# A change to a kernel

A Trainium2 kernel in raw Bass. Each change is traced through the code before it is run; then its result is given, and at the end why.

## The inputs

From the reference program:

~~~python
D_MODEL = 1024
BATCH = 1
SEQ = 128
DEPTH = 2
DEC_BATCH = 1
DEC_SEQ = 1024
PAST_LEN = 128
GRID_W = 64
N_EVEN = (DEPTH + 1) // 2
N_ODD = DEPTH // 2
EPS = 1e-6
W_A = D_MODEL
H_A = 8
BW_A = W_A // H_A
CONV_W = 4
LRU_C = 8.0
W_B = D_MODEL
G_B = 8
GW_B = W_B // G_B
IN_E = 2 * W_A + 2 * W_B
OUT_E = W_A + W_B
H_C = 8
DK_C = D_MODEL // H_C
DV_C = 2 * D_MODEL // H_C
QK_C = H_C * DK_C
W_C = H_C * DV_C
IN_O = 2 * QK_C + 3 * W_C + 4 * H_C
CHUNK = 128
kernel_name = 'hybrid_rglru_fourier_mlstm_step'
_drawn_inputs = setup_inputs
def setup_inputs(seed: int = 0) -> dict:
    key = jax.random.key(seed)
    ks = jax.random.split(key, 32)
    f32 = jnp.float32
    def nrm(k, shape, s):
        return jax.random.normal(k, shape, f32) * s
    u = jax.random.uniform(ks[0], (N_EVEN, 2, W_A), f32, 0.9, 0.999)
    a = u ** (1.0 / LRU_C)
    lru_lambda = jnp.log(a) - jnp.log1p(-a)
    b_if = jnp.concatenate([nrm(ks[1], (N_ODD, 2, 1, H_C), 0.1),
                            3.0 + 3.0 * jax.random.uniform(ks[2], (N_ODD, 2, 1, H_C), f32)], axis=2)
    return {
        'x_prompt': nrm(ks[3], (BATCH, SEQ, D_MODEL), 1.0),
        'x_sample': nrm(ks[4], (DEC_BATCH, DEC_SEQ, D_MODEL), 1.0),
        'c': nrm(ks[5], (DEC_BATCH, D_MODEL), 1.0),
        'state_lru': nrm(ks[6], (DEC_BATCH, N_EVEN, 2, W_A), 0.5),
        'state_mlstm_C': nrm(ks[7], (DEC_BATCH, N_ODD, 2, H_C, DK_C, DV_C), 0.05),
        'state_mlstm_n': nrm(ks[8], (DEC_BATCH, N_ODD, 2, H_C, DK_C), 0.5),
        'state_mlstm_m': jax.random.uniform(ks[9], (DEC_BATCH, N_ODD, 2, H_C), f32, 0.0, 2.0),
        'c_ctx': nrm(ks[10], (D_MODEL,), 1.0),
        'w_mod': nrm(ks[11], (DEPTH, D_MODEL, 3 * D_MODEL), 0.5 * D_MODEL ** -0.5),
        'b_mod': nrm(ks[12], (DEPTH, 3 * D_MODEL), 0.02),
        'g_pre': 1.0 + nrm(ks[13], (DEPTH, D_MODEL), 0.02),
        'g_post': 1.0 + nrm(ks[14], (DEPTH, D_MODEL), 0.02),
        'w_in_e': nrm(ks[15], (N_EVEN, D_MODEL, IN_E), D_MODEL ** -0.5),
        'conv_w': nrm(ks[16], (N_EVEN, CONV_W, W_A), CONV_W ** -0.5),
        'conv_b': nrm(ks[17], (N_EVEN, W_A), 0.02),
        'w_rg': nrm(ks[18], (N_EVEN, 2, H_A, BW_A, BW_A), BW_A ** -0.5),
        'b_rg': nrm(ks[19], (N_EVEN, 2, W_A), 0.02),
        'w_ig': nrm(ks[20], (N_EVEN, 2, H_A, BW_A, BW_A), BW_A ** -0.5),
        'b_ig': nrm(ks[21], (N_EVEN, 2, W_A), 0.02),
        'lru_lambda': lru_lambda,
        'w_four': nrm(ks[22], (N_EVEN, G_B, GW_B, GW_B), GW_B ** -0.5),
        'b_four': nrm(ks[23], (N_EVEN, W_B), 0.02),
        'w_out_e': nrm(ks[24], (N_EVEN, OUT_E, D_MODEL), OUT_E ** -0.5),
        'w_in_o': nrm(ks[25], (N_ODD, D_MODEL, IN_O), D_MODEL ** -0.5),
        'b_if': b_if,
        'w_out_o': nrm(ks[26], (N_ODD, W_C, D_MODEL), W_C ** -0.5),
    }
def setup_inputs(seed=0):
    import zlib
    import numpy as np
    out = dict(_drawn_inputs(seed))
    spreads = {}
    factors = {'state_mlstm_C': 8.0,
     'state_mlstm_n': 2.807,
     'state_mlstm_m': 4.761,
     'b_rg': 8.0,
     'b_ig': 6.779,
     'b_four': 6.792}
    for name, (base, spread) in spreads.items():
        noise = np.random.default_rng([zlib.crc32(name.encode()), seed]).standard_normal(out[name].shape)
        drawn = base * np.exp(spread * noise) if base else spread * noise
        out[name] = __import__('jax').numpy.asarray(drawn.astype(out[name].dtype))
    for name, factor in factors.items():
        out[name] = (out[name] * factor).astype(out[name].dtype)
    return out
~~~

## The kernel

This version passes the check below. Parts that the changes do not touch are left out, as marked.

~~~python
import numpy as np
import concourse.bass as bass
from concourse import mybir
F32, F32R = mybir.dt.float32, mybir.dt.float32r
ALU = mybir.AluOpType
ACT = mybir.ActivationFunctionType
ds = bass.ds
P = 128
D = 1024
KC = D // P
NCTX, NLAT = 128, 1024
T = NCTX + NLAT
NT = T // P
NJ, JW = 3, T // 3
H = 8
EPS = 1e-6
GAP = 3
TP = T + GAP
JP = TP // 3
# ... lines 20 to 23 left out
    def __init__(self, eng, sem, base=0):
        self.eng, self.sem, self.base, self.n = eng, sem, base, 0
# ... lines 26 to 29 left out
def build(nc, a, out):
    sem = nc.alloc_semaphore
    bottom = [(nc.sbuf_base + 31) // 32 * 32]
    def sb(name, shape, dt=F32, at=None):
        at = bottom if at is None else at
        t = nc.alloc_sbuf_tensor_at(name, list(shape), dt, offset=at[0])
        at[0] += (int(np.prod(shape[1:])) * 4 + 31) // 32 * 32
        assert at[0] <= nc.sbuf_usable_end, (name, at[0])
        return t
# ... lines 39 to 55 left out
    LAM = sb("lru_lambda", [P, 2, KC])
# ... lines 57 to 63 left out
    PS = nc.alloc_psum_tensor("psum_groups", [P, 2, 3, 512], F32)
# ... lines 65 to 74 left out
    def w_split_hi(act, pair, slot):
# ... lines 76 to 78 left out
        act.activation(WHI[:, slot, :], WRAW[:, slot, :], ACT.Copy).then_inc(w_hi, 1)
    def w_split_lo(dve, pair, slot):
        dve.wait_ge(w_hi, pair * 2 + slot + 1)
        dve.tensor_tensor(WLO[:, slot, :], WRAW[:, slot, :], WHI[:, slot, :].bitcast(F32), ALU.subtract).then_inc(w_lo, 1)
    def in_tile(w, col):
        return w.rearrange("(k p) n -> p k n", p=P)[:, :, ds(col, P)]
    def project(pe, pair, slot, group, hi, lo, k0=0, start=True, stop=True, ready=None, middle=None):
        pe.wait_ge(w_lo, pair * 2 + slot + 1)
        for k in range(KC):
# ... lines 88 to 91 left out
            for m, (w, h) in enumerate(((WHI, hi), (WHI, lo), (WLO, hi))):
# ... lines 93 to 101 left out
    def project_group(pe, pair, slot, bank, g, hi, lo, k0=0, start=True, stop=True, ready=None, middle=None):
        pe.wait_ge(w_lo, pair * 2 + slot + 1)
        for k in range(KC):
# ... lines 105 to 108 left out
            for m, (w, h) in enumerate(((WHI, hi), (WHI, lo), (WLO, hi))):
# ... lines 110 to 124 left out
    def modulate(eng, out, x, l, k, c):
        return eng.activation(out, x, ACT.Identity, scale=AM[:, l, k, c:c + 1], bias=SH[:, l, k, c:c + 1])
# ... lines 127 to 130 left out
    def setup():
# ... lines 132 to 136 left out
        TMP = sb("norm_tmp", [P, 2, T], at=list(z))
# ... lines 138 to 207 left out
        def on_scalar(act):
# ... lines 209 to 212 left out
            def x_copy(t):
                act.wait_ge(x_turned, t + 1)
                act.activation(XT[:, :, t * P:(t + 1) * P],
                               PS[:, 1, 0:2, :].rearrange("p b (k n) -> p (b k) n", n=P), ACT.Copy).then_inc(xT_act, 1)
# ... lines 217 to 222 left out
            act.activation(VT[:], PX[:, 1, 0:96], ACT.Copy).then_inc(vec_ready, 1)
            act.wait_ge(vec_ready, 1)
            act.activation(SC[:].rearrange("p c k -> p (c k)"), VT[:, 0:16], ACT.Tanh, scale=0.5).then_inc(cond_tanh, 1)
# ... lines 226 to 242 left out
            act.activation(STD[:], SSQ[:], ACT.Sqrt, scale=1.0 / D, bias=EPSB[:]).then_inc(x_std, 1)
            act.wait_ge(vec_turned, 2)
            turned = PX[:, 1, P:2 * P]
            act.activation(PRM[:, :, TAP:TAP + 5], turned[:, 0:40].rearrange("p (c k) -> p k c", c=5), ACT.Copy)
            for col, at in ((HBR, 40), (HBI, 56), (H0, 72)):
                act.activation(PRM[:, :, col:col + 6:5], turned[:, at:at + 16].rearrange("p (d k) -> p k d", d=2), ACT.Copy)
            act.activation(LAM[:], turned[:, 88:104].rearrange("p (d k) -> p d k", d=2), ACT.Copy).then_inc(prm_in, 1)
            w_split_hi(act, 0, 0)
            act.wait_ge(wm_used, KC)
            act.activation(MR[:], PX[:, 0, :], ACT.Copy).then_inc(mod_rows, 1)
            act.wait_ge(mod_ready, 1)
            for k in range(KC):
                act.wait_ge(normed, k + 1)
                if k >= 2:
                    act.wait_ge(h_lo, k - 1)
                if k % 2 == 0:
                    for t0, t1, c in SEGS:
                        modulate(act, TMP[:, 0, t0:t1], XN[:, k, t0:t1], 0, k, c).then_inc(modulated, 1)
                act.wait_ge(modulated, 2 * (k + 1))
                act.activation(HHI[:, k, :], TMP[:, k % 2, :], ACT.Copy).then_inc(h_hi, 1)
        def on_vector(dve):
            ch = Chain(dve, dve_chain)
            dve.wait_ge(cond_tanh, 1)
            ch.link(dve.scalar_tensor_tensor(SC[:], SC[:], 1.0, VT[:, 0:16].rearrange("p (c k) -> p c k", c=2),
                                             ALU.add, ALU.mult))
            ch.link(dve.tensor_scalar(SC[:], SC[:], 0.5, None, ALU.mult))
            dve.wait_ge(zero_ready, 1)
            dve.tensor_copy(SCP[:, :, 0:2], SC[:].rearrange("p c k -> p k c")).then_inc(cond_ready, 1)
            for t in range(0, NT, 2):
                dve.wait_ge(x_turned, t + 1)
                dve.tensor_copy(XT[:, :, t * P:(t + 1) * P],
                                PS[:, 0, 0:2, :].rearrange("p b (k n) -> p (b k) n", n=P)).then_inc(xT_dve, 1)
            dve.wait_ge(x_std, 1)
            dve.reciprocal(STD[:], STD[:]).then_inc(x_rstd, 1)
            dve.wait_ge(x_spread, 1)
            dve.wait_ge(xT_act, 4)
            dve.wait_ge(xT_dve, 5)
            for k in range(KC):
                dve.tensor_tensor(by_bank(XN[:, k, :]), by_bank(XT[:, k, :]), PS[:, 1, :, 0:JW], ALU.mult).then_inc(normed, 1)
            w_split_lo(dve, 0, 0)
            dve.wait_ge(mod_turned, 1)
            mod = PX[:, 1, :].rearrange("p (b j r) -> p j b r", b=4, j=4)[:, :, :, 0:2]
            ch.link(dve.tensor_tensor(MD[:].rearrange("p (j b) c -> p j b c", b=4), mod,
                                      BM[:, 0, 0:16].rearrange("p (j b) -> p j b", b=4).unsqueeze(3).to_broadcast([P, 4, 4, 2]),
                                      ALU.add))
            dve.tensor_copy(SH[:, 0], MD[:, 0:8, :])
            ch.link(dve.tensor_scalar(AM[:, 0], MD[:, 8:16, :], 1.0, None, ALU.add))
            dve.tensor_tensor(AM[:, 0], AM[:, 0], GN[:, 0, 0, :].unsqueeze(2).to_broadcast([P, 8, 2]),
                              ALU.mult).then_inc(mod_ready, 1)
            dve.wait_ge(mod_ready, 1)
            for k in range(KC):
                if k % 2 == 0:
                    if k:
                        dve.wait_ge(h_lo, k)
                    dve.wait_ge(modulated, 2 * (k + 1))
                    for t0, t1, c in SEGS:
                        dve.tensor_scalar(TMP[:, 1, t0:t1], XN[:, k + 1, t0:t1], AM[:, 0, k + 1, c:c + 1],
                                          SH[:, 0, k + 1, c:c + 1], ALU.mult, ALU.add).then_inc(modulated, 1)
                dve.wait_ge(h_hi, k + 1)
                dve.tensor_tensor(HLO[:, k, :], TMP[:, k % 2, :], HHI[:, k, :].bitcast(F32), ALU.subtract).then_inc(h_lo, 1)
        return {"sync": on_sync, "gpsimd": on_gpsimd, "tensor": on_tensor, "scalar": on_scalar, "vector": on_vector}
    def log1p(dve, ch, E, S, S2, between=None):
        ch.link(dve.tensor_scalar(S, E, 2.0, None, ALU.add))
        ch.link(dve.reciprocal(S, S))
        ch.link(dve.tensor_tensor(S, S, E, ALU.mult))
        ch.link(dve.tensor_tensor(S2, S, S, ALU.mult))
        ch.link(dve.tensor_scalar(E, S2, 1.0 / 17, None, ALU.mult))
        for m in range(7, 0, -1):
            ch.link(dve.scalar_tensor_tensor(E, E, 1.0 / (2 * m + 1), S2, ALU.add, ALU.mult))
            if between:
                between(m)
        ch.link(dve.scalar_tensor_tensor(E, E, 1.0, S, ALU.add, ALU.mult))
        ch.link(dve.tensor_scalar(S, E, 2.0, None, ALU.mult))
    scan_bytes = 4 * ((4 * 2 * TP + 31) // 32 * 32)
    mix_zone = [zone + scan_bytes]
    GZ = sb("z_silu", [P, T], at=mix_zone)
    ZH = sb("z_half", [P, T], at=mix_zone)
    YT = sb("mixed_y", [P, T], at=mix_zone)
    FIN = sb("lru_final", [P, 2, KC], at=mix_zone)
    CH = sb("channel_dft", [P, 2, P], at=mix_zone)
    TB = sb("token_dft", [P, 8, 2, P], at=mix_zone)
    WF = sb("w_four", [P, 2, P], at=mix_zone)
    B4 = sb("b_four", [P, KC], at=mix_zone)
    r_out, i_out, lru_y_ready, lru_y_out = (sem(s) for s in (
        "r_evacuated", "i_evacuated", "lru_y_ready", "lru_y_stored"))
    XB = sb("xb", [P, T], at=mix_zone)
# ... lines 329 to 335 stand in the diff
    MD = sb("mod_rest", [P, 32, 2], at=mix_zone)
    MR = sb("mod_rest_rows", [P, 4, 2 * P], at=list(mix_zone))
    lru_zone = [mix_zone[0]]
    table_in = sem("tables_loaded")
    wf_in = [sem("w_four_loaded_0"), sem("w_four_loaded_1")]
    def lru():
        z = list(lru_zone)
        XA = sb("xa_padded", [P, TP + 3], at=z)
        LT = sb("lru_softplus", [P, 3, 2 * KC], at=z)
        GW = sb("gate_weights", [P, 4, P], at=z)
        XC = sb("xa_convolved", [P, TP], at=z)
        z = [zone]
        T1 = sb("gate_r", [P, 2, TP], at=z)
        T2 = sb("gate_i", [P, 2, TP], at=z)
# ... lines 350 to 364 stand in the diff
                for n, w in enumerate((a["w_rg"], a["w_ig"])):
                    pool.dma_start(GW[:, 2 * n:2 * n + 2, :], w[0][:, ds(i, 1)].rearrange("d a p n -> p (d a) n")
                                   ).then_inc(gw_in, 16)
            def finish_y(i, first):
                parts = ((0, NCTX, 0), (NCTX, T, LAT))
                pool.wait_ge(scanned, i + 1)
                for t0, t1, p0 in parts:
                    both = HT[:, 0, p0:p0 + t1 - t0]
                    pool.tensor_tensor(both, both, HT[:, 1, p0:p0 + t1 - t0], ALU.add).then_inc(summed, 1)
                pool.wait_ge(summed, i * 2 + 2)
                if not first:
                    pool.wait_ge(y_out, i * 16)
                for t0, t1, p0 in parts:
                    ins = pool.tensor_tensor(YT[:, t0:t1], HT[:, 0, p0:p0 + t1 - t0], GZ[:, t0:t1], ALU.mult)
                    if t0 == 0:
                        ins.then_inc(summed_ctx, 1)
                ins.then_inc(y_ready, 1)
                pool.wait_ge(summed_ctx, i + 1)
                pool.wait_ge(y_ready, i + 1)
                pool.dma_start(y_dram[ds(i, 1)].rearrange("a p t -> p (a t)"), YT[:]).then_inc(y_out, 16)
            setup_over(pool)
            gate_weights(0)
# ... lines 387 to 393 stand in the diff
            with pool.Fori(1, KC - 1) as i:
                block_of(i, False)
# ... lines 396 to 404 stand in the diff
            setup_over(sp)
            with nc.allow_non_contiguous_dma("a vector, one element per partition"):
                sp.dma_start(B4[:], a["b_four"][0].rearrange("(k p) -> p k", p=P)).then_inc(table_in, 16)
            sp.dma_start(CH[:], a["channel_dft"]).then_inc(table_in, 16)
            sp.dma_start(TB[:], a["token_dft"]).then_inc(table_in, 16)
            with sp.Fori(1, KC - 1) as i:
                w_load(sp, i + 1, 0, in_tile(a["w_in_e"][0], i * P + P))
                w_load(sp, i + 1, 1, in_tile(a["w_in_e"][0], i * P + P + D))
            for slot in range(2):
# ... lines 414 to 421 stand in the diff
                            if d:
                                pe.wait_ge(r_out, i * 2 + 1)
                            elif isinstance(i, int) and i == KC - 1:
                                pe.wait_ge(xb_out, 1)
                            else:
# ... lines 427 to 435 stand in the diff
            project(pe, 0, 1, 1, hhi, hlo)
            pe.wait_ge(x_out, 1)
            next_x(1)
            gates(0)
            def block_of(i):
                pe.wait_ge(i_out, i * 2)
                project(pe, i, 1, 1, hhi, hlo)
                pe.wait_ge(r_out, i * 2)
                next_x(i + 1)
                gates(i)
            with pe.Fori(1, KC - 1) as i:
                block_of(i)
            block_of(KC - 1)
        def prm(i, col):
            return PRM[:, ds(i, 1), col]
        def on_scalar(act):
# ... lines 452 to 460 stand in the diff
                projected(act, i, 0)
                if not first:
                    act.wait_ge(conv, i)
                act.activation(XA[:, 2:2 + NCTX], PS[:, 0, 0, 0:NCTX], ACT.Copy)
                act.activation(XA[:, 2 + LAT:2 + JW + GAP], PS[:, 0, 0, NCTX:JW], ACT.Copy)
                act.activation(by_bank(XA[:, 2 + JW + GAP:2 + TP]), PS[:, 0, 1:3, 0:JW], ACT.Copy).then_inc(x_out, 1)
                w_split_hi(act, i + 1, 0)
            def z_evacuate(i, first=False):
                projected(act, i, 1)
                if not first:
                    act.wait_ge(var1, i * 2)
                act.activation(by_bank(ZT[:]), PS[:, 1, :, 0:JW], ACT.Tanh, scale=0.5)
                act.activation(by_bank(ZH[:]), PS[:, 1, :, 0:JW], ACT.Copy, scale=0.5).then_inc(z_out, 1)
                w_split_hi(act, i + 1, 1)
            def block_of(i, first, last=False):
                if last:
                    projected(act, KC, 0)
                    act.activation(by_bank(XB[:]), PS[:, 0, :, 0:JW], ACT.Copy).then_inc(xb_out, 1)
                    w_split_hi(act, KC + 1, 0)
                else:
                    x_evacuate(i + 1)
                if not first:
                    act.wait_ge(scanned, i)
                def gate_i_out(d):
                    act.wait_ge(mm, i * 4 + 1 + 2 * d)
                    act.activation(by_bank(T2[:, d, :], JP), PS[:, 1, :, 0:JP], ACT.Tanh, scale=0.5,
                                   bias=prm(i, HBI + 5 * d)).then_inc(i_out, 1)
                def gate_r_out(d):
                    act.wait_ge(mm, i * 4 + 2 + 2 * d)
                    act.activation(by_bank(T1[:, d, :], JP), PS[:, 0, :, 0:JP], ACT.Tanh, scale=0.5,
                                   bias=prm(i, HBR + 5 * d)).then_inc(r_out, 1)
                def decay(d):
                    act.wait_ge(r_out, i * 2 + 1 + d)
                    act.activation(A[:, d, :], T1[:, d, :], ACT.Exp, scale=prm(i, NEG + 5 * d),
                                   bias=prm(i, NEG + 5 * d)).then_inc(r_tanh, 1)
                def decay_squared(d):
                    act.activation(HT[:, d, :], T1[:, d, :], ACT.Tanh, scale=prm(i, POS + 5 * d),
                                   bias=prm(i, POS + 5 * d)).then_inc(r_tanh, 1)
                    act.wait_ge(r_tanh, i * 4 + 2 + 2 * d)
                    act.activation(T1[:, d, :], A[:, d, :], ACT.Square).then_inc(squared, 1)
                gate_i_out(0)
                gate_r_out(0)
                gate_i_out(1)
                decay(0)
                gate_r_out(1)
                if not first:
                    act.wait_ge(y_ready, i)
                decay_squared(0)
                decay(1)
                decay_squared(1)
                for d in range(2):
# ... lines 512 to 520 stand in the diff
            block_of(KC - 1, False, last=True)
        def on_vector(dve):
            ch = Chain(dve, dve_chain)
            w_split_lo(dve, 0, 1)
# ... lines 525 to 531 stand in the diff
            ch.link(dve.tensor_tensor(LT[:, 1, :], LT[:, 0, :], LT[:, 1, :], ALU.add))
            for d in range(2):
                sp_d = LT[:, 1, KC * d:KC * d + KC]
                dve.tensor_scalar(PRM[:, :, NEG + 5 * d], sp_d, -4.0, None, ALU.mult)
                dve.tensor_scalar(PRM[:, :, POS + 5 * d], sp_d, 4.0, None, ALU.mult)
                for col in (HBR, HBI):
                    ins = dve.tensor_scalar(PRM[:, :, col + 5 * d], PRM[:, :, col + 5 * d], 0.5, None, ALU.mult)
            ins.then_inc(prm_ready, 1)
            dve.wait_ge(prm_ready, 1)
            def convolve(i, first=False):
                dve.wait_ge(x_out, i + 1)
                if not first:
                    dve.wait_ge(mm, i * 4)
                ch.link(dve.tensor_scalar(XC[:], XA[:, 0:TP], prm(i, TAP), prm(i, CB), ALU.mult, ALU.add))
                for j in range(1, 4):
                    ins = dve.scalar_tensor_tensor(XC[:], XA[:, j:j + TP], prm(i, TAP + j), XC[:], ALU.mult, ALU.add)
# ... lines 548 to 556 stand in the diff
                if not first:
                    dve.wait_ge(y_ready, i)
                ch.link(dve.scalar_tensor_tensor(GZ[:], ZT[:], 1.0, ZH[:], ALU.add, ALU.mult))
                dve.wait_ge(conv, i + 1)
                for d in range(2):
                    dve.wait_ge(i_out, i * 2 + 1 + d)
                    ins = dve.scalar_tensor_tensor(T2[:, d, :], T2[:, d, :], 1.0, XC[:], ALU.add, ALU.mult)
                ch.link(ins)
                w_split_lo(dve, i + 2, 0)
                for d in range(2):
                    dve.wait_ge(squared, i * 2 + 1 + d)
                    dve.scalar_tensor_tensor(T1[:, d, :], T1[:, d, :], 1.0, HT[:, d, :], ALU.add,
                                             ALU.mult).then_inc(var1, 1)
                    if d == 0 and not last:
                        convolve(i + 1)
                for d in range(2):
                    dve.wait_ge(root, i * 2 + 1 + d)
                    ch.link(dve.tensor_tensor(T2[:, d, :], T2[:, d, :], T1[:, d, :], ALU.mult))
                    for t0, t1, h0 in ((0, NCTX, 0.0), (LAT, TP, prm(i, H0 + 5 * d))):
                        w = slice(t0, t1) if d == 0 else slice(t1 - 1, None if t0 == 0 else t0 - 1, -1)
                        ins = dve.tensor_tensor_scan(HT[:, d, w], A[:, d, w], T2[:, d, w], h0, op0=ALU.mult, op1=ALU.add)
                    ch.link(ins)
# ... lines 579 to 584 stand in the diff
            with dve.Fori(1, KC - 1) as i:
                ch.base, ch.n = before + i * LINKS, 0
                block_of(i, False)
            ch.base, ch.n = before + (KC - 1) * LINKS, 0
            block_of(KC - 1, False, last=True)
        return {"sync": on_sync, "gpsimd": on_gpsimd, "tensor": on_tensor, "scalar": on_scalar, "vector": on_vector}
    def fourier():
        WM = sb("w_mod_rest", [P, KC, D], at=[zone])
        wm_in, mod_part, mod_rows, mod_done = (sem(s) for s in (
            "w_mod_rest_loaded", "mod_rest_summed", "mod_rest_rows_ready", "mod_rest_turned"))
        CHUNK0 = 2
        cw_done, cw_out = sem("cw_product"), sem("cw_ready")
        f_done, ua_done, ub_done = sem("dft_product"), sem("ua_product"), sem("ub_product")
        y_out = four_y_out
        ua_out, ub_out, zb_out, y_ready = (sem(s) for s in (
            "ua_ready", "ub_ready", "zb_ready", "fourier_y_ready"))
        tf_ready = sem("token_transform_ready")
        dve_chain = sem("fourier_dve_chain")
        half = 1.0 / np.sqrt(2.0)
        def on_sync(sp):
            def w_mod_columns(q):
                if q:
                    sp.wait_ge(mod_part, q)
                src = a["w_mod"][0][:, 2 * D:3 * D] if q == 0 else a["w_mod"][1][:, (q - 1) * D:q * D]
                sp.dma_start(WM[:], src.rearrange("(k p) n -> p k n", p=P)).then_inc(wm_in, 16)
            for slot in range(2):
                w_load(sp, KC + 1, slot, in_tile(a["w_in_e"][0], P + (2 + slot) * D))
            sp.wait_ge(lru_y_ready, KC)
            w_mod_columns(0)
            for i in range(1, KC - 1):
                for slot in range(2):
                    w_load(sp, i + KC + 1, slot, in_tile(a["w_in_e"][0], i * P + P + (2 + slot) * D))
                if 2 <= i < 5:
                    w_mod_columns(i - 1)
            for slot in range(2):
                w_load(sp, 2 * KC, slot, out_tile(a["w_out_e"][0], slot, 0))
            projected(sp, 2 * KC - 1, 1)
            for n in range(KC):
                sp.wait_ge(*((lru_y_out, 16 * KC) if n < KC // 2 else (y_out, 16 * (2 * n - KC + 2))))
                load_y(sp, n, 0)
        def on_gpsimd(pool):
            def store_y(i):
                pool.wait_ge(y_ready, i + 1)
                pool.dma_start(y_dram[ds(i + KC, 1)].rearrange("a p t -> p (a t)"), YT[:]).then_inc(y_out, 16)
            with pool.Fori(0, KC // 2 - 1) as m:
                for slot in range(2):
                    pool.wait_ge(cw_done, m * 2 + 1 + slot)
                    pool.dma_start(WF[:, slot, :], a["w_four"][0][ds(m * 2 + 2 + slot, 1)].rearrange("a p n -> p (a n)")
                                   ).then_inc(wf_in[slot], 16)
                    store_y(m * 2 + slot)
            store_y(KC - 2)
            store_y(KC - 1)
            pool.wait_ge(y_out, 16 * KC)
        def on_tensor(pe):
            pe.wait_ge(table_in, 48)
            def channel_weights(m, slot):
                pe.wait_ge(wf_in[slot], m * 16 + 16)
                pe.wait_ge(cw_out, m * 2 + slot)
                pe.wait_ge(ub_out, m * 2 + slot)
                for part in range(2):
                    ins = pe.matmul(PX[:, 1, 256 + part * P:256 + (part + 1) * P], CH[:, part, :], WF[:, slot, :],
                                    start=True, stop=True, skip_group_check=True)
                ins.then_inc(cw_done, 1)
            def to_tokens(first, last, bank, done):
                for t in range(first, last):
                    ins = pe.matmul(bank(t - first), XB[:, t * P:(t + 1) * P], CW[:].rearrange("p a n -> p (a n)"),
                                    start=True, stop=True, skip_group_check=True)
                ins.then_inc(done, 1)
            def token_transform(i):
                pe.wait_ge(tf_ready, i + 1)
                pe.wait_ge(zb_out, i + 1)
                for k1 in range(8):
                    for part in range(2):
                        pe.matmul(PS[:, 1, k1 // 4, (k1 % 4) * P:(k1 % 4 + 1) * P], TF[:, k1, part, :],
                                  TB[:, k1, part, :], start=part == 0, stop=part == 1, skip_group_check=True)
                for part in range(2):
                    ins = pe.matmul(PS[:, 1, 2, 0:P], Z[:, 0, part, :], TB[:, 0, part, :],
                                    start=part == 0, stop=part == 1)
                ins.then_inc(f_done, 1)
            def modulation(i, q):
# ... lines 665 to 703 left out
        def on_scalar(act):
            def group(i, first):
# ... lines 706 to 710 left out
                act.activation(CW[:].rearrange("p a n -> p (a n)"), PX[:, 1, 256:512], ACT.Copy).then_inc(cw_out, 1)
                if not first:
                    projected(act, i + KC, 0)
                    act.activation(by_bank(XB[:]), PS[:, 0, :, 0:JW], ACT.Copy).then_inc(xb_out, 1)
                    w_split_hi(act, i + KC + 1, 0)
                q = i - CHUNK0
                if 0 <= q < 4:
                    act.wait_ge(mod_part, q + 1)
                    act.activation(MR[:, q, :], PX[:, 1, 0:256], ACT.Copy).then_inc(mod_rows, 1)
                act.wait_ge(ua_done, i + 1)
                flat = PS[:, 0].rearrange("p b (t r n) -> p (b t) r n", t=2, r=2)
                act.activation(Z[:, 0], flat[:, 0], ACT.Copy, scale=float(np.sqrt(NLAT / NCTX)))
                act.activation(Z[:, 1:6], flat[:, 1:6], ACT.Copy).then_inc(ua_out, 1)
                act.wait_ge(ub_done, i + 1)
                act.activation(Z[:, 6:8], PX[:, 0, :].rearrange("p (t r n) -> p t r n", t=2, r=2), ACT.Copy)
                act.activation(Z[:, 8], PX[:, 1, 0:256].rearrange("p (r n) -> p r n", r=2), ACT.Copy).then_inc(ub_out, 1)
# ... lines 727 to 729 left out
                act.activation(by_bank(GZ[:]), PS[:, 1, :, 0:JW], ACT.Tanh, scale=0.5)
                act.activation(by_bank(ZH[:]), PS[:, 1, :, 0:JW], ACT.Copy, scale=0.5).then_inc(zb_out, 1)
            for i in range(KC):
                group(i, i == 0)
        def on_vector(dve):
# ... lines 735 to 737 left out
            def eight_points(i):
                add, sub = ALU.add, ALU.subtract
# ... lines 740 to 821 left out
    def outputs(l, w_out, seq0, next_tiles, y_stored=None):
# ... lines 823 to 1028 left out
        def on_scalar(act):
# ... lines 1030 to 1032 left out
            for k in range(2 * KC):
# ... lines 1034 to 1037 left out
                act.activation(yhi(k), ylo(k).bitcast(F32), ACT.Copy).then_inc(y_hi, 1)
# ... lines 1039 to 1042 left out
            def evacuate_wide(o):
                projected(act, *seq(2 * o + 1))
                act.activation(OUT[:, o, 0:NCTX], PS[:, o % 2, 0, 0:NCTX], ACT.Copy, scale=gain(o, 1))
                act.activation(OUT[:, o, NCTX:JW], PS[:, o % 2, 0, NCTX:JW], ACT.Copy, scale=gain(o, 0))
                act.activation(by_bank(OUT[:, o, JW:T]), PS[:, o % 2, 1:NJ, 0:JW], ACT.Copy, scale=gain(o, 0))
# ... lines 1048 to 1050 left out
            def evacuate_part(n):
# ... lines 1052 to 1060 left out
                for t0, t1, c in segments(g):
                    ins = act.activation(OUTG[:, o - WIDE, t0 - g * JW:t1 - g * JW], bank_of(n)[:, t0 - g * JW:t1 - g * JW],
                                         ACT.Copy, scale=gain(o, c))
                ins.then_inc(part_out, 1)
            def root_y(g):
                act.wait_ge(y_summed, G0 + g + 1)
                act.activation(STD[:, 0, :], PX[:, YB, 0:NJ], ACT.Sqrt, scale=1.0 / D, bias=EPSB[:]).then_inc(y_std, 1)
# ... lines 1068 to 1074 left out
            def root_x(g):
                act.wait_ge(x_summed, g + 1)
                act.activation(STD[:, 1, :], PX[:, XB, 0:NJ], ACT.Sqrt, scale=1.0 / D, bias=EPSB[:]).then_inc(x_std, 1)
# ... lines 1078 to 1082 left out
            def rows_out(t):
                act.wait_ge(turned, t + 1)
                places = (PS[:, 1, 2, :], PX[:, 0, :])
                for b in range(2):
                    ins = act.activation(HN[:, 4 * b:4 * b + 4, t * P:(t + 1) * P],
                                         places[b].rearrange("p (k n) -> p k n", n=P), ACT.Copy)
# ... lines 1089 to 1119 left out
            else:
                for t in range(2 * NJ, NT):
                    act.wait_ge(turned, t + 1)
                    src = PS[:, 1, 2, :] if t % NJ == 0 else PS[:, 0, 0, :] if t % NJ == 1 else PS[:, 0, 2, :]
                    act.activation(HN[:, 0:4, t * P:(t + 1) * P], src.rearrange("p (k n) -> p k n", n=P), ACT.Copy).then_inc(rows_act, 1)
        def on_vector(dve):
            for k in range(2 * KC):
                dve.wait_ge(y_hi, 2 * KC * l + k + 1)
                dve.tensor_tensor(ylo(k), ylo(k).bitcast(F32), yhi(k).bitcast(F32), ALU.subtract).then_inc(y_lo, 1)
# ... lines 1129 to 1152 left out
            def next_x(g, ks):
                for n, k in enumerate(ks):
# ... lines 1155 to 1165 left out
            def rest_of_h(g, k):
                dve.wait_ge(h_hi, KC * (g + 1) + k + 1)
                for t0, t1, c in segments(g):
                    ins = dve.scalar_tensor_tensor(H2LO[:, k, t0:t1], HN[:, k, t0:t1], SH[:, 1, k, c:c + 1],
                                                   H2HI[:, k, t0:t1].bitcast(F32), ALU.add, ALU.subtract)
# ... lines 1171 to 1219 left out
    def mlstm():
# ... lines 1221 to 1227 left out
        GP_ROWS = sb("gate_products", [P, T], at=list(z))
# ... lines 1229 to 1241 left out
        assert z[0] <= h_at + 2 * KC * T * 4, z[0] - h_at
# ... lines 1243 to 1314 left out
        def on_sync(sp):
# ... lines 1316 to 1326 left out
            for d, r in parts:
                for n, dst in enumerate((IG, FG)):
# ... lines 1329 to 1398 left out
        def on_tensor(pe):
            def gates_to_tokens():
                pe.wait_ge(exps_ready, 4)
                for n, rows in enumerate((A, E, WK)):
# ... lines 1403 to 1462 left out
            def values(j, first, last, done, middle=None):
                for k in range(KC):
# ... lines 1465 to 1471 left out
                    for t in range(first, last):
                        n = t - first
                        dst = PS[:, 0, n // 2, n % 2 * DV:(n % 2 + 1) * DV]
                        for m, (h, w) in enumerate(((H2HI, WHI), (H2HI, WLO), (H2LO, WHI))):
# ... lines 1476 to 1534 left out
        def on_scalar(act):
            group = PS[:, 0, :, 0:JW]
            rows = PS[:, 0].rearrange("p b (t n) -> p (b t) n", n=DV)
            def weights(j, p):
                act.wait_ge(d_args, j + 1)
                act.activation(DM[p][:], DM[p][:], ACT.Exp).then_inc(d_exp, 1)
            def body(j, p, qkv, ml, post):
# ... lines 1542 to 1544 left out
                if ml and not post:
                    act.wait_ge(args_ready, 1)
                    act.activation(WI[:], WI[:], ACT.Exp).then_inc(exps_ready, 1)
                    act.activation(E[:], S2[:], ACT.Exp, scale=-1.0).then_inc(exps_ready, 1)
                    act.activation(WK[:], WK[:], ACT.Exp).then_inc(exps_ready, 1)
                    act.activation(DR[:], DR[:], ACT.Exp).then_inc(exps_ready, 1)
                for n in jobs(j):
# ... lines 1552 to 1555 left out
                    if n == 0:
                        ins = act.activation(by_bank(QT[p][:]), group, ACT.Copy, scale=float(DK) ** -0.5)
                    elif n == 1:
                        ins = act.activation(by_bank(KT[p][:]), group, ACT.Copy)
                    elif n == 2:
                        ins = act.activation(V[p][:, 0:6, 0:DV], rows, ACT.Copy)
                    elif n == 3:
                        ins = act.activation(V[p][:, 6:9, 0:DV], rows[:, 0:3], ACT.Copy)
                    elif n in (4, 6):
                        if post or n == 6:
                            act.wait_ge(g_ready, j * 2 + ((n - 4) // 2 - 2))
                        ins = act.activation(by_bank(TO[:]), group, ACT.Tanh, scale=0.5)
                    else:
# ... lines 1569 to 1571 left out
                        act.activation(by_bank(TZ[:]), group, ACT.Tanh, scale=0.5)
                        ins = act.activation(by_bank(G[:, b * T:(b + 1) * T]), group, ACT.Copy, scale=0.25)
# ... lines 1574 to 1576 left out
                    if n == 0 and not ml:
                        act.wait_ge(f_ready, 1)
                        act.activation(E[:], FG[:], ACT.Abs).then_inc(f_abs, 1)
                        act.wait_ge(f_abs, 1)
                        act.activation(E[:], E[:], ACT.Exp, scale=-1.0).then_inc(exp_ready, 1)
# ... lines 1582 to 1587 left out
            act.activation(by_bank(GP_ROWS[96:128, :]), PS[96:128, 1, :, 0:JW], ACT.Copy).then_inc(rows_sb, 1)
            run(act, body)
        def on_vector(dve):
# ... lines 1591 to 1593 left out
            def forget_gates(between):
# ... lines 1595 to 1601 left out
                ch.link(dve.scalar_tensor_tensor(S[:], FG[:], 0.0, S[:], ALU.min, ALU.subtract))
# ... lines 1603 to 1606 left out
                ch.link(dve.tensor_tensor(A[:], IG[:], B[:], ALU.subtract))
# ... lines 1608 to 1627 left out
                dve.tensor_tensor(WI[:].rearrange(rows3, n=P), MP[:].unsqueeze(2).to_broadcast(spread),
                                  M[:].rearrange(rows3, n=P), ALU.subtract)
                dve.tensor_tensor(WK[:].rearrange(rows3, n=P), A[:].rearrange(rows3, n=P),
                                  ME[:].unsqueeze(2).to_broadcast(spread), ALU.subtract)
                ch.link(dve.tensor_tensor(DR[:], MP[:], ME[:], ALU.subtract))
# ... lines 1633 to 1653 left out
            def weigh_k(h):
                ch.link(dve.tensor_copy(TK[:], TOK[:, :, :, ds(h, 1), :].rearrange("p q d h c -> p q (d h) c")))
                ch.link(dve.tensor_copy(DC[:], DEC[:, :, ds(h, 1), :].rearrange("p d h c -> p (d h) c")))
                for r, (t0, t1) in enumerate(ROUNDS):
# ... lines 1658 to 1665 left out
            def weigh_scores(h, q):
                dve.wait_ge(d_exp, h + 1)
                for r, (t0, t1) in enumerate(ROUNDS):
# ... lines 1669 to 1684 left out
            def step(h, s, post):
# ... lines 1686 to 1706 left out
                for d, t in enumerate(tiles):
# ... lines 1708 to 1772 left out
            class Heads:
                def start(self):
                    self.before = ch.n
                def turn(self, m, b):
                    assert b == 0 or ch.n == LINKS, ch.n
                    ch.base, ch.n = m * (2 * LINKS) + (self.before + (b - 2) * LINKS), 0
                def stop(self):
                    assert ch.n == LINKS, ch.n
# ... lines 1781 to 1832 left out
OUTS = [("y_prompt", (1, NCTX, D)), ("y_sample", (1, NLAT, D)), ("new_lru", (1, 1, 2, D)),
# ... lines 1834 to 1846 left out
~~~

## The check

Each version is built for the chip and then run in the instruction-level simulator with its race detector on. The run must end, and the outputs must be finite and agree with the reference within bounds. A version can fail by a data race, a semaphore race, a deadlock, NaN or inf, wrong values, a read of memory that it has not written, or a refusal by the build. The simulator fills memory that was never written with NaN and refuses most reads of bytes that still belong to an earlier tile.

## Change 1, to the kernel above

~~~diff
--- before.py
+++ after.py
@@ -329,7 +329,14 @@
     xb_out = sem("xb_ready")
     CW = sb("channel_weights", [P, 2, P], at=mix_zone)
     ZT = sb("z_tanh_a", [P, T], at=list(mix_zone))
+    split_zone = [mix_zone[0] + 4 * T]
+    GWH = sb("gate_weights_hi", [P, 4, P], F32R, at=split_zone)
+    GWL = sb("gate_weights_lo", [P, 4, P], F32R, at=split_zone)
     Z = sb("token_major", [P, NT, 2, P], at=mix_zone)
+    assert split_zone[0] <= mix_zone[0]
+    split_zone = list(mix_zone)
+    XCH = sb("xa_convolved_hi", [P, TP + 2], F32R, at=split_zone)
+    XCL = sb("xa_convolved_lo", [P, TP + 2], F32R, at=split_zone)
     S = sb("butterfly", [P, 2, 4, 2, P], at=mix_zone)
     M = sb("butterfly_mid", [P, 4, 2, P], at=mix_zone)
     TF = sb("transformed", [P, 8, 2, P], at=mix_zone)
@@ -350,15 +357,15 @@
         A = sb("decay", [P, 2, TP], at=z)
         HT = sb("tanh_then_state", [P, 2, TP], at=z)
         assert z[0] <= zone + scan_bytes
-        gw_in = sem("gate_weights_loaded")
+        gw_in, g_hi, g_lo = sem("gate_weights_loaded_then_final_states_stored"), sem("gate_operands_hi"), sem("gate_operands_lo")
         mm = sem("lru_products")
         z_out, x_out = sem("za_evacuated"), sem("xa_evacuated")
         pads, conv, squared, var1, root = (sem(s) for s in (
             "pads_zero", "xa_conv_ready", "decay_ready", "one_minus_a2_ready", "root_ready"))
         y_ready, y_out = lru_y_ready, lru_y_out
-        lam_exp, prm_ready, fin_out = sem("lambda_exp"), sem("lru_params_ready"), sem("lru_final_stored")
+        lam_steps, prm_ready = sem("lambda_abs_then_exp"), sem("lru_params_ready")
         scanned, summed, summed_ctx = sem("states_ready"), sem("states_added"), sem("context_y_ready")
-        r_tanh, lam_abs = sem("gate_r_read"), sem("lambda_abs")
+        r_tanh = sem("gate_r_read")
         dve_chain = sem("lru_dve_chain")
         def on_gpsimd(pool):
             def gate_weights(i):
@@ -387,7 +394,7 @@
             for slot in range(2):
                 pool.dma_start(WF[:, slot, :], a["w_four"][0, slot]).then_inc(wf_in[slot], 16)
             def block_of(i, first):
-                pool.wait_ge(mm, i * 4 + 4)
+                pool.wait_ge(g_lo, i * 2 + 2)
                 gate_weights(i + 1)
                 finish_y(i, first)
             block_of(0, True)
@@ -396,9 +403,9 @@
             finish_y(KC - 1, False)
             with nc.allow_non_contiguous_dma("final states, one element per partition"):
                 for d in range(2):
-                    pool.dma_start(out["new_lru"][0, 0, d].rearrange("(k p) -> p k", p=P), FIN[:, d, :]).then_inc(fin_out, 16)
+                    pool.dma_start(out["new_lru"][0, 0, d].rearrange("(k p) -> p k", p=P), FIN[:, d, :]).then_inc(gw_in, 16)
             pool.wait_ge(y_out, 16 * KC)
-            pool.wait_ge(fin_out, 32)
+            pool.wait_ge(gw_in, KC * 32 + 32)
         def on_sync(sp):
             for slot in range(2):
                 w_load(sp, 1, slot, in_tile(a["w_in_e"][0], P + slot * D))
@@ -414,8 +421,7 @@
                 w_load(sp, KC, slot, in_tile(a["w_in_e"][0], (2 + slot) * D))
         def on_tensor(pe):
             def gates(i):
-                pe.wait_ge(gw_in, i * 32 + 32)
-                pe.wait_ge(conv, i + 1)
+                pe.wait_ge(g_lo, i * 2 + 2)
                 for d in range(2):
                     for what in (1, 0):
                         if what == 0:
@@ -427,9 +433,10 @@
                                 pe.wait_ge(x_out, i + 2)
                         else:
                             pe.wait_ge(*((i_out, i * 2 + 1) if d else (z_out, i + 1)))
-                        for j in range(NJ):
-                            ins = pe.matmul(PS[:, what, j, 0:JP], GW[:, 2 * what + d, :], XC[:, j * JP:(j + 1) * JP],
-                                            start=True, stop=True)
+                        for m, (w, x) in enumerate(((GWH, XCH), (GWH, XCL), (GWL, XCH))):
+                            for j in range(NJ):
+                                ins = pe.matmul(PS[:, what, j, 0:JP + 1], w[:, 2 * what + d, :], x[:, j * JP:(j + 1) * JP + 1],
+                                                start=m == 0, stop=m == 2)
                         ins.then_inc(mm, 1)
             def next_x(i):
                 project(pe, i, 0, 0, hhi, hlo)
@@ -452,9 +459,9 @@
             w_split_hi(act, 0, 1)
             act.wait_ge(prm_in, 1)
             setup_over(act)
-            act.activation(LT[:, 0, :], LAM[:].rearrange("p d k -> p (d k)"), ACT.Abs).then_inc(lam_abs, 1)
-            act.wait_ge(lam_abs, 1)
-            act.activation(LT[:, 0, :], LT[:, 0, :], ACT.Exp, scale=-1.0).then_inc(lam_exp, 1)
+            act.activation(LT[:, 0, :], LAM[:].rearrange("p d k -> p (d k)"), ACT.Abs).then_inc(lam_steps, 1)
+            act.wait_ge(lam_steps, 1)
+            act.activation(LT[:, 0, :], LT[:, 0, :], ACT.Exp, scale=-1.0).then_inc(lam_steps, 1)
             act.wait_ge(pads, 1)
             act.wait_ge(prm_ready, 1)
             def x_evacuate(i, first=False):
@@ -512,9 +519,16 @@
                     act.wait_ge(var1, i * 2 + 1 + d)
                     act.activation(T1[:, d, :], T1[:, d, :], ACT.Sqrt, scale=0.25).then_inc(root, 1)
                 if not last:
+                    gate_operands(i + 1)
                     z_evacuate(i + 1)
+            def gate_operands(i):
+                act.wait_ge(gw_in, i * 32 + 32)
+                act.activation(GWH[:], GW[:], ACT.Copy).then_inc(g_hi, 1)
+                act.wait_ge(conv, i + 1)
+                act.activation(XCH[:, 0:TP], XC[:], ACT.Copy).then_inc(g_hi, 1)
             x_evacuate(0, True)
             z_evacuate(0, True)
+            gate_operands(0)
             block_of(0, True)
             with act.Fori(1, KC - 1) as i:
                 block_of(i, False)
@@ -525,7 +539,7 @@
             setup_over(dve)
             dve.memset(XA[:], 0.0).then_inc(pads, 1)
             dve.wait_ge(prm_in, 1)
-            dve.wait_ge(lam_exp, 1)
+            dve.wait_ge(lam_steps, 2)
             log1p(dve, ch, LT[:, 0, :], LT[:, 1, :], LT[:, 2, :])
             lam = LAM[:].rearrange("p d k -> p (d k)")
             ch.link(dve.tensor_scalar(LT[:, 0, :], lam, -1.0, 0.0, ALU.mult, ALU.max))
@@ -548,9 +562,15 @@
                     if j < 3:
                         ch.link(ins)
                 ins.then_inc(conv, 1)
+            def gate_operands(i):
+                dve.wait_ge(g_hi, i * 2 + 1)
+                dve.tensor_tensor(GWL[:], GW[:], GWH[:].bitcast(F32), ALU.subtract).then_inc(g_lo, 1)
+                dve.wait_ge(g_hi, i * 2 + 2)
+                dve.tensor_tensor(XCL[:, 0:TP], XC[:], XCH[:, 0:TP].bitcast(F32), ALU.subtract).then_inc(g_lo, 1)
             w_split_lo(dve, 1, 0)
             convolve(0, first=True)
             w_split_lo(dve, 1, 1)
+            gate_operands(0)
             before = ch.n
             def block_of(i, first, last=False):
                 dve.wait_ge(z_out, i + 1)
@@ -579,6 +599,7 @@
                     ins = dve.tensor_copy(FIN[:, d, ds(i, 1)], HT[:, d, NCTX - 1:NCTX] if d == 0 else HT[:, d, 0:1])
                 ins.then_inc(scanned, 1)
                 if not last:
+                    gate_operands(i + 1)
                     w_split_lo(dve, i + 2, 1)
             block_of(0, True)
             LINKS = ch.n - before
~~~

### Trace

1. The hunks, in diff order.
 - Allocation: GWH and GWL at `mix_zone[0] + 4 * T` (upper half of Z), XCH and XCL `[P, TP + 2]` after Z, over S, M and TF.
 - Semaphores: g_hi and g_lo are new; gw_in takes over fin_out; lam_steps merges lam_abs and lam_exp.
 - Pool: `block_of` waits g_lo instead of mm; final stores increment gw_in, and the end waits `KC * 32 + 32`.
 - Tensor: `gates` waits g_lo, then nine F32R matmuls of JP+1 columns per product replace three F32 ones.
 - Scalar: lambda steps renamed; `gate_operands` writes GWH and XCH.
 - Vector: waits lam_steps 2; `gate_operands` writes GWL and XCL.

2. Sizes. T=1152, TP=1155, JP=385, NJ=3. Scan zone: 4*((9240+31)//32*32)=36992 bytes. From there GZ, ZH, YT take 13824, FIN 64, CH 1024, TB 8192, WF 1024, B4 32, XB 4608, CW 1024, so Z starts at zone+66784 and ends at zone+76000. GWH and GWL occupy 71392..75488, inside Z, so the assert holds. ZT ends at 71392, exactly where GWH begins. XCH is 76000..80640 and XCL 80640..85280. S, M and TF run to 96480, and lru_zone begins later still, after MD. XA, LT, GW and XC therefore do not overlap the splits. The bottom of memory does not grow.

3. Do later users of these bytes collide? Z is written in fourier by ScalarE after `ua_done`, which TensorE increments after its last LRU products; the Trainium skill's PSUM page says matmuls complete in program order. S is built from evacuated products, downstream of the same chain. GWL and XCL readers outside TensorE do not exist. Earlier users belong to setup; ScalarE and VectorE pass `setup_over` before the first `gate_operands`. The body of `setup_over` is left out, but it already guards the whole lru region.

4. Semaphore counts of g_hi and g_lo. Trip i=0: ScalarE raises g_hi to 1, then 2; VectorE waits 1, raises g_lo to 1, waits 2, raises it to 2; TensorE and Pool wait 2. Trip 3: g_hi 7 and 8, g_lo 8. Trip 7: g_hi 15 and 16, g_lo 16. Trip 7's operands are made in `block_of(6)`, the last Fori trip, where `not last` holds. The last block makes none. Each semaphore has one incrementing engine.

5. Can GWH or XCH be overwritten while still read? ScalarE writes trip i+1 after `gate_r_out(1)`, which waits `mm` i*4+4, so all gate products of trip i are complete. TensorE itself waited g_lo 2i+2, hence VectorE's reads of GWH and XCH in trip i are finished too. VectorE writes GWL only after g_hi 2(i+1)+1, raised after the same mm wait. This closes.

6. GW reload. Pool waits g_lo 2i+2: for i=0, 2. That count means VectorE read GW and XC, and g_hi 2 before it means ScalarE read GW. `gate_weights(1)` then starts, and ScalarE waits gw_in 64 before its next copy. Old TensorE reads of GW no longer exist, so losing the mm wait costs nothing. `finish_y` retains its own scanned wait.

7. XC. `convolve(i+1)` waits mm 4(i+1). That implies g_lo 2(i+1), and therefore that ScalarE and VectorE have read the old XC in `gate_operands`. ScalarE's next read waits conv i+2. VectorE's read of XC in `gate_operands` comes after g_hi, whose second increment follows ScalarE's conv wait, so its own convolution write is ordered through a semaphore.

8. Deadlock at the start? ScalarE runs `x_evacuate(0)`, `z_evacuate(0)`, `gate_operands(0)`. VectorE runs `w_split_lo(1, 0)`, convolve, `w_split_lo(1, 1)`, whose w_hi 4 comes from `z_evacuate(0)`, before ScalarE waits conv 1. TensorE does `project(0,1)`, `next_x(1)` and then waits g_lo 2. For product what=0 it waits x_out 2; ScalarE's `block_of(0)` supplies it from `next_x(1)`, already issued. No cycle.

9. Middle trip, i=3. ScalarE, after four roots' worth of d work, waits gw_in 160; Pool issued that after g_lo 8. conv 5 is raised by `convolve(4)`, placed before VectorE's root waits. VectorE then waits g_hi 9 and 10, and afterwards `w_split_lo(5, 1)` waits w_hi 12 from `z_evacuate(4)`. That evacuation needs `project(4, slot 1)`, whose w_lo 10 was raised at the end of trip 2. `next_x(5)` needs w_lo 11, raised mid trip 3. No cycle. Trip 6 leads to block 7, where TensorE waits xb_out 1 and ScalarE supplies it first.

10. Merged semaphores. gw_in reaches 8*32=256 from weights; final stores come after `finish_y(7)`, so every wait on gw_in by ScalarE has passed. The final wait is 288 = 256+32. lam_steps: ScalarE raises 1, waits 1, raises 2; VectorE waits 2. No other increment can satisfy either. The Chain counts do not change, as `gate_operands` makes no link.

11. Arithmetic and operands. GWH and XCH are ScalarE Copy outputs in F32R, the residues VectorE subtractions, the same form as WHI and WLO. Three products hi*hi, hi*lo, lo*hi drop only the lo*lo term. start at m=0 and stop at m=2 per bank; the three j groups lie in separate banks, so one group's clear leaves the others' bits alone. 386 columns fit 512. Column 385 of each bank is not read by `by_bank(..., JP)` from `PS[..., 0:JP]`.

12. Who writes the extra input column? For j=0 and 1 columns 385 and 770 are inside 0:TP. For j=2 the slice is 770:1156, so column 1155 of XCH and XCL is read, and only 0:TP is written. Their addresses are zone+80620 and zone+85260. Is this memory never written? Setup's buffers in that zone are left out; its tensors XT and XN alone would be 36864 bytes each, and a modulation weight block goes with them, which would reach these bytes if all start at the zone. The printed lines neither show nor exclude it. The value goes only to output column 385 of bank 2, since moving columns are independent, and this column is never evacuated. So neither wrong nor nonfinite gates follow, only a possible complaint about the read.

13. Weighing. Orderings, counts and aliasing all close. The riskiest new access is column 1155 in the j=2 matmul. Its result is cut off by `PS[:, 0, :, 0:JP]` and `PS[:, 1, :, 0:JP]`, while setup has probably written the bytes before `setup_over`. A pass is the likelier forecast, with a refused unwritten read as the remaining danger.

Verdict before the run: it passes the check (chance of passing: 66 in 100).

### Result

The version read memory that it had not written, or went out of bounds.

~~~text
RuntimeError: Attempt to read data for sbuf tensor xa_convolved_hi_81 (id: 38) accessed memory that's potentially conflicting with
  - w_mod_rows_92 (line 35, 
~~~

## Trying a fix

Step 12 names it: the j=2 slice 770:1156 reads column 1155 beyond the written 0:TP. The message places that read in xa_convolved_hi, over bytes still owned by w_mod_rows; line 35 allocates that earlier tile, and the message is cut there. xa_convolved_lo has the same gap.

~~~diff
--- before.py
+++ after.py
@@ -464,4 +464,6 @@
             act.activation(LT[:, 0, :], LT[:, 0, :], ACT.Exp, scale=-1.0).then_inc(lam_steps, 1)
             act.wait_ge(pads, 1)
+            act.activation(XCH[:, TP:TP + 2], XA[:, 0:2], ACT.Copy)
+            act.activation(XCL[:, TP:TP + 2], XA[:, 0:2], ACT.Copy)
             act.wait_ge(prm_ready, 1)
             def x_evacuate(i, first=False):
~~~

Columns 0 and 1 of XA stay zero after the memset counted by pads, so both pads receive finite F32R values before the first g_hi increment. TensorE reaches them through g_hi and g_lo, and no later lru write touches them. No count or space changes. The remaining risk is a further fault behind the refused read, such as a left-out guard or a value bound. Chance of passing: 86 in 100.

The patched version passed the check.

The pass confirms that once both pads are written before `gate_operands(0)`, the check accepts the wider matmuls; the patched version was not run on a chip. The patch cures the fault for the check: the tiles themselves hold finite values there. It keeps the whole change and every count, and adds two ScalarE copies. They need `XA[:, 0:2]` to be written and finite only when they run; what XA holds afterwards does not matter to them. That they write after the last use of `w_mod_rows` rests on ScalarE's earlier `act.wait_ge(wm_used, KC)`, whose increments are left out; the check reported no race there. The XCH line was never run without the XCL line, so the XCL line's separate need is not proven by a run.

## Why change 1 failed

The stated check decides it: it refuses most reads of bytes that still belong to an earlier tile, this matmul's among them, whether or not the product made from them is used. Before the change nothing could reach past the written range, because the matmul read `XC[:, j * JP:(j + 1) * JP]`, which ends at TP, and `convolve` writes all of XC.

The filler's value has no meaning for the result. By the Trainium skill's page "TensorE: Matmul & The Clock Gate", the moving columns stream through one by one, and ScalarE reads only `PS[:, 1, :, 0:JP]` and `PS[:, 0, :, 0:JP]`.

On a chip. Only the checker objects to this; by the code and the pages no harm to the result on a chip follows (not run).

The trace in hindsight. Step 12 found the column and its addresses correctly and named the possible complaint; step 13 weighed it wrongly. Step 12 asked "Is this memory never written?" and step 13 took comfort that "setup has probably written the bytes before `setup_over`". That is no protection: the check refuses bytes that still belong to another tile, and never-written bytes hold NaN, whose read also counts as a failure. Both branches fail, so the left-out setup layout was not needed. Step 13 also leaned on the result being cut off, although the check judges the read. The patched version gives the column a value of its own and needs no new wait.

Two smaller statements are off. Step 1 puts XCH and XCL "over S, M and TF"; XCL ends at zone+85280, while M runs to zone+88288, so TF is not reached. Step 9's "four roots' worth" should be two, one per d. The counts of steps 4, 6, 8 and 10, and the byte sums of step 2, recount correctly.

To carry over. When a read, such as a matmul's moving slice, is widened, compare the last trip's slice end with the writers' end under that name; here an unused output column did not excuse the read, and an older tile's data made it a refusal.
